# A change to a kernel

A Trainium2 kernel in Tile. Each change is traced through the code before it is run; then its result is given, and at the end why.

## The inputs

From the reference program:

~~~python
D_MODEL = 1024
BATCH = 1
SEQ = 512
DEPTH = 2
N_EVEN = (DEPTH + 1) // 2
N_ODD = DEPTH // 2
BLOCK = 128
D_FF = 2816
EPS = 1e-6
SB_HEADS = 8
SB_HEAD_DIM = 64
SB_WIDTH = SB_HEADS * SB_HEAD_DIM
SG_GROUPS = 8
SG_GROUP_DIM = 64
SG_WIDTH = SG_GROUPS * SG_GROUP_DIM
SG_CHUNK = 128
EVEN_IN = 3 * SB_WIDTH + 2 * SG_WIDTH
EVEN_MIX = SB_WIDTH + SG_WIDTH
MLA_HEADS = 16
MLA_NOPE = 64
MLA_ROPE = 32
MLA_QK = MLA_NOPE + MLA_ROPE
MLA_V = 64
MLA_Q_LORA = 512
MLA_KV_LORA = 256
MLA_IN = MLA_Q_LORA + MLA_KV_LORA + MLA_ROPE
MLA_MIX = MLA_HEADS * MLA_V
ROPE_THETA = 10000.0
MEM_TOKENS = 256
MEM_HEADS = 4
MEM_HEAD_DIM = D_MODEL // MEM_HEADS
kernel_name = 'hybrid_sb_gmlp_mla_macaron_trunk'
~~~

The reference program's inputs, by name, type and shape:

~~~text
x: float32 [1, 512, 1024]
mem: float32 [1, 256, 1024]
positions: int32 [1, 512]
ffn_pre_norm: float32 [2, 1024]
ffn_pre_w_gu: float32 [2, 1024, 5632]
ffn_pre_w_down: float32 [2, 2816, 1024]
mix_norm: float32 [2, 1024]
sbg_w_in: float32 [1, 1024, 2560]
sgu_ln_gain: float32 [1, 512]
sgu_ln_bias: float32 [1, 512]
sgu_w: float32 [1, 8, 128, 128]
sgu_b: float32 [1, 8, 128]
sbg_w_out: float32 [1, 1024, 1024]
mla_w_in: float32 [1, 1024, 800]
mla_q_lora_gain: float32 [1, 512]
mla_kv_lora_gain: float32 [1, 256]
mla_w_uq: float32 [1, 512, 1536]
mla_w_ukv: float32 [1, 256, 2048]
mla_q_gain: float32 [1, 96]
mla_k_gain: float32 [1, 96]
mla_w_out: float32 [1, 1024, 1024]
xmem_norm: float32 [2, 1024]
xmem_mem_norm: float32 [2, 1024]
xmem_wq: float32 [2, 1024, 1024]
xmem_wkv: float32 [2, 1024, 2048]
xmem_q_gain: float32 [2, 256]
xmem_k_gain: float32 [2, 256]
xmem_wo: float32 [2, 1024, 1024]
ffn_post_norm: float32 [2, 1024]
ffn_post_w_gu: float32 [2, 1024, 5632]
ffn_post_w_down: float32 [2, 2816, 1024]
~~~

## The kernel

This version passes the check below. Parts that the changes do not touch are left out, as marked.

~~~python
from contextlib import ExitStack
import concourse.bass as bass
import concourse.tile as tile
from concourse import mybir
from concourse.masks import make_identity
F32 = mybir.dt.float32
F32R = mybir.dt.float32r
I32 = mybir.dt.int32
AF = mybir.ActivationFunctionType
ALU = mybir.AluOpType
AX = mybir.AxisListType
P = 128
D = 1024
S = 512
KT = D // P
NT = S // P
FF = 2816
NFF = FF // P
EPS = 1e-6
M = 256
MT = M // P
class Trunk:
    def __init__(self, ctx, tc, a, stop=None):
        self.tc, self.nc, self.a, self.stop = tc, tc.nc, a, stop
        nc = self.nc
        self.uid = 0
        e = ctx.enter_context
        self.cp = e(tc.tile_pool(name="const", bufs=1))
        self.xp = e(tc.tile_pool(name="xres", bufs=1))
        self.wr = e(tc.tile_pool(name="wraw", bufs=5))
        self.ws = e(tc.tile_pool(name="wsplit", bufs=4))
        self.hp = e(tc.tile_pool(name="hsplit", bufs=1))
        self.sp = e(tc.tile_pool(name="small", bufs=2))
        self.pA = e(tc.tile_pool(name="psA", bufs=2, space=bass.MemoryType.PSUM))
        self.constants()
    def nm(self, s):
        self.uid += 1
        return f"{s}_{self.uid}"
    def t(self, pool, shape, tag, dt=F32, bufs=None):
        kw = {} if bufs is None else {"bufs": bufs}
        return pool.tile(shape, dt, tag=tag, name=self.nm(tag), **kw)
    def constants(self):
        nc, cp, a = self.nc, self.cp, self.a
        self.gc = self.t(cp, [P, 10, KT], "gc")
        nc.sync.dma_start(out=self.gc, in_=a["gcols"])
        self.first = self.gran(a["w_gu0"][0], KT, P, lo="dve") if self.stop in (None, 1) else None
        self.x = [self.t(self.xp, [P, S], f"x{f}") for f in range(KT)]
        for f in range(KT):
            nc.sync.dma_start(out=self.x[f], in_=a["xT"][f])
        self.ident = self.t(cp, [P, P], "ident")
        make_identity(nc, self.ident)
        self.ones = self.t(cp, [P, P], "ones")
        nc.vector.memset(self.ones, 1.0)
        self.rbc = self.t(cp, [P, S], "rbc")
    def split(self, hi, lo, src, eng_hi="act", eng_lo="dve"):
        nc = self.nc
        if eng_hi == "act":
            nc.scalar.copy(out=hi, in_=src)
        else:
            nc.vector.tensor_copy(out=hi, in_=src)
        e = nc.vector if eng_lo == "dve" else nc.gpsimd
        e.tensor_tensor(out=lo, in0=src, in1=hi.bitcast(F32), op=ALU.subtract)
    def gran(self, src, kt, cols, lo="pool"):
        nc = self.nc
        raw = self.t(self.wr, [P, kt * cols], "wr")
        nc.sync.dma_start(out=raw, in_=src)
        hi = self.t(self.ws, [P, kt * cols], "wh", F32R)
        lo_ = self.t(self.ws, [P, kt * cols], "wl", F32R)
        self.split(hi, lo_, raw, "act", lo)
        r = lambda z: z.rearrange("p (k c) -> p k c", k=kt)
        return r(hi), r(lo_)
    def mm3(self, out, A, B, start, stop):
        mm = self.nc.tensor.matmul
        mm(out, lhsT=A[0], rhs=B[0], start=start, stop=False, skip_group_check=True)
        mm(out, lhsT=A[0], rhs=B[1], start=False, stop=False, skip_group_check=True)
        mm(out, lhsT=A[1], rhs=B[0], start=False, stop=stop, skip_group_check=True)
    def rsqrt(self, ssq, n, scale, eps, shape=None):
        nc, sp = self.nc, self.sp
        v = self.t(sp, [P, n], "rs_v", bufs=3)
        nc.vector.tensor_scalar(out=v, in0=ssq, scalar1=scale, scalar2=eps, op0=ALU.mult, op1=ALU.add)
        y = self.t(sp, [P, n], "rs_y", bufs=3)
        nc.vector.tensor_scalar(out=y.bitcast(I32), in0=v.bitcast(I32), scalar1=-0.5, scalar2=float(0x5F3759DF),
                                op0=ALU.mult, op1=ALU.add)
        u = self.t(sp, [P, n], "rs_u", bufs=2)
        for _ in range(3):
            nc.vector.tensor_tensor(out=u, in0=y, in1=y, op=ALU.mult)
            nc.vector.scalar_tensor_tensor(out=u, in0=u, scalar=-0.5, in1=v, op0=ALU.mult, op1=ALU.mult)
            nc.vector.scalar_tensor_tensor(out=y, in0=u, scalar=1.5, in1=y, op0=ALU.add, op1=ALU.mult)
        return y
    def prep(self, g, f):
        nc = self.nc
        if f == 0:
            self.hh, self.hl = [], []
        hh = self.t(self.hp, [P, S], f"hh{f}", F32R)
        hl = self.t(self.hp, [P, S], f"hl{f}", F32R)
        col = self.gc[:, g, f:f + 1]
        nc.scalar.activation(out=hh, in_=self.x[f], func=AF.Copy, scale=col)
        nc.vector.scalar_tensor_tensor(out=hl, in0=self.x[f], scalar=col, in1=hh.bitcast(F32),
                                       op0=ALU.mult, op1=ALU.subtract)
        self.hh.append(hh)
        self.hl.append(hl)
    def squares(self, f):
        nc = self.nc
        if f == 0:
            self.sqs = self.t(self.sp, [P, S], "sqs", bufs=1)
            nc.scalar.activation(out=self.sqs, in_=self.x[f], func=AF.Square)
        else:
            q = self.t(self.sp, [P, S], "sq", bufs=2)
            nc.scalar.activation(out=q, in_=self.x[f], func=AF.Square)
            nc.vector.tensor_tensor(out=self.sqs, in0=self.sqs, in1=q, op=ALU.add)
    def stats(self, pp, tag, bufs=None, bc=False):
        nc = self.nc
        ps = self.t(pp, [P, S], tag, bufs=bufs)
        for t in range(NT):
            nc.tensor.matmul(ps[:, t:t + 1], lhsT=self.sqs[:, t * P:(t + 1) * P], rhs=self.ones[:, 0:1],
                             start=(t == 0), stop=(t == NT - 1), skip_group_check=True)
        y = self.rsqrt(ps[:, 0:NT], NT, 1.0 / D, EPS)
        self.rc = self.t(self.sp, [P, NT], "rc", bufs=2)
        nc.vector.tensor_copy(out=self.rc, in_=y)
        if not bc:
            return
        dg = self.t(self.sp, [P, NT, P], "dg", bufs=1)
        for t in range(NT):
            nc.vector.tensor_scalar(out=dg[:, t, :], in0=self.ident, scalar1=self.rc[:, t:t + 1], scalar2=None,
                                    op0=ALU.mult)
        ps = self.t(pp, [P, S], tag, bufs=bufs)
        for t in range(NT):
            nc.tensor.matmul(ps[:, t * P:(t + 1) * P], lhsT=self.ones, rhs=dg[:, t, :],
                             start=(t == 0), stop=(t == NT - 1), skip_group_check=True)
        nc.scalar.copy(out=self.rbc, in_=ps)
    def psA(self, shape=None):
        return self.t(self.pA, shape or [P, S], "A")
    @staticmethod
    def run_all(steps):
        for _ in steps:
            pass
    def out_half(self, ps, w, src, kh, first):
        wh, wl = self.gran(w, 4, 256)
        for m in range(2):
            for k in range(4):
                c = slice(m * P, (m + 1) * P)
                self.mm3(ps[m], (wh[:, k, c], wl[:, k, c]), src[4 * kh + k], first and k == 0, not first and k == 3)
                yield
    def out_proj(self, pp, tag, w, src, order, g, begun=None):
        nc = self.nc
        for mp in range(4):
            if begun and mp in begun:
                ps = begun[mp]
            else:
                ps = [self.psA() if mp in (0, 3) else self.t(pp, [P, S], tag) for _ in range(2)]
                self.run_all(self.out_half(ps, w[mp * 2 + order[0]], src, order[0], True))
            self.run_all(self.out_half(ps, w[mp * 2 + order[1]], src, order[1], False))
            for m in range(2):
                f = mp * 2 + m
                nc.vector.tensor_tensor(out=self.x[f], in0=self.x[f], in1=ps[m], op=ALU.add)
                self.prep(g, f)
            for m in range(2):
                self.squares(mp * 2 + m)
    def ffn(self, w_gu, w_dn, g_next, out=None):
        nc, tc = self.nc, self.tc
        with tc.tile_pool(name=self.nm("ffn"), bufs=1) as fp, \
                tc.tile_pool(name=self.nm("ffps"), bufs=5, space=bass.MemoryType.PSUM) as pp:
            H = NFF // 2
            for half in range(2):
                acts = []
                for j in range(H):
                    jj = half * H + j
                    pg = self.t(pp, [P, S], "mm")
                    pu = self.t(pp, [P, S], "mm")
                    for ps, w in ((pg, w_gu[jj]), (pu, w_gu[NFF + jj])):
                        wh, wl = self.first or self.gran(w, KT, P)
# ... lines 172 to 174 left out
                    if jj == 0:
                        self.stats(pp, "st", 1, True)
                    t1 = self.t(fp, [P, S], "t1", bufs=2)
                    t2 = self.t(fp, [P, S], "t2", bufs=2)
# ... lines 179 to 186 left out
                for m in range(KT):
                    ps = self.psA()
                    for k0, nk in ((0, 6), (6, 5)):
                        wh, wl = self.gran(w_dn[half * KT + m, :, k0 * P:(k0 + nk) * P], nk, P)
                        for k in range(nk):
                            self.mm3(ps, (wh[:, k, :], wl[:, k, :]), acts[k0 + k], k0 + k == 0, k0 + k == H - 1)
                    nc.vector.scalar_tensor_tensor(out=self.x[m], in0=ps, scalar=0.5, in1=self.x[m],
                                                   op0=ALU.mult, op1=ALU.add)
                    if half == 1:
                        if g_next is not None:
# ... lines 197 to 200 left out
    def tok_chunk(self, pp, tag, grans):
        ps = [self.t(pp, [P, 2, 256], tag, bufs=4) for _ in range(NT // 2)]
        for hf in range(2):
            wh, wl = self.gran(grans[hf], 4, 256)
            for k in range(4):
                kk = hf * 4 + k
                for t in range(NT):
                    c = slice(t * P, (t + 1) * P)
                    self.mm3(ps[t // 2][:, t % 2, :], (self.hh[kk][:, c], self.hl[kk][:, c]),
                             (wh[:, k, :], wl[:, k, :]), kk == 0 and t % 2 == 0, kk == KT - 1)
        return ps
    def even(self):
        nc, tc, a = self.nc, self.tc, self.a
        with ExitStack() as outer:
            op = outer.enter_context(tc.tile_pool(name="evo", bufs=1))
# ... lines 216 to 218 left out
            with tc.tile_pool(name="sgu", bufs=1) as p, \
                    tc.tile_pool(name="sgups", bufs=1, space=bass.MemoryType.PSUM) as pp:
                self.sgu(p, pp, v, og)
            with tc.tile_pool(name="sb", bufs=1) as p, \
                    tc.tile_pool(name="sbps", bufs=5, space=bass.MemoryType.PSUM) as pp:
# ... lines 224 to 232 left out
        for dst, src in ((lg, "sgu_lg"), (lb, "sgu_lb"), (sb, "sgu_b"), (wt, "sgu_wT")):
# ... lines 234 to 241 left out
        st = self.t(p, [P, NT, 6], "bnst")
# ... lines 243 to 246 left out
        for dst, c0 in ((g, 0), (u, 2)):
# ... lines 248 to 283 left out
    def stick(self, p, pp, v, ob, src):
        nc, a = self.nc, self.a
        AT = {1: (0, 0), 3: (0, 384), 2: (1, 0), 0: (2, 0)}
        BLK = ((1, 3), (2,), (0,))
        UW = (512, 256, 512)
        W = tuple(S - j * P for j in range(NT))
# ... lines 290 to 300 left out
        def strict(z, u):
            d = z.rearrange("p (b c) -> p b c", c=P)
            d = d[:, 0:4:3, :] if u == 0 else d[:, 0:1, :]
            nc.vector.tensor_tensor(out=d, in0=d, in1=neg[:, None, :].to_broadcast(list(d.shape)), op=ALU.add)
        def proj(qk, pr, s):
            ps = self.psA()
            wh, wl = self.gran(a["sbg_w_qk"][s * 4 + pr], KT, P, lo="dve")
# ... lines 308 to 319 left out
        qk = [[] for _ in range(4)]
        begun = {}
        def filler():
            for pr in range(1, 4):
                for s in range(2):
                    yield from proj(qk[pr], pr, s)
            for mp in range(2):
                begun[mp] = [self.psA() if mp == 0 else self.t(pp, [P, S], "z") for _ in range(2)]
                yield from self.out_half(begun[mp], a["sbg_w_out"][mp * 2 + 1], src, 1, True)
        fill = filler()
        def take(n):
            for _ in range(n):
                next(fill, None)
        def scores(h):
            q, k_ = qk[h // 2]
            r = slice(h % 2 * 64, h % 2 * 64 + 64)
            st = []
            for u in range(3):
                z = self.t(pp, [P, S], "z")
                n = UW[u]
                for i, j in enumerate(BLK[u]):
                    c = slice(j * P, (j + 1) * P)
                    o = AT[j][1]
                    self.mm3(z[:, o:o + W[j]], (k_[0][r, c], k_[1][r, c]), (q[0][r, j * P:], q[1][r, j * P:]),
                             i == 0, False)
                x1 = self.t(p, [P, n], f"t1{u}", bufs=2)
                x2 = self.t(p, [P, n], f"t2{u}", bufs=2)
                xh = self.t(p, [P, n], f"th{u}", F32R, bufs=2)
                xl = self.t(p, [P, n], f"tl{u}", F32R, bufs=2)
                z = z[:, 0:n]
                strict(z, u)
                nc.scalar.activation(out=x1, in_=z, func=AF.Abs)
                nc.scalar.activation(out=x1, in_=x1, func=AF.Exp, scale=-1.0)
                nc.scalar.activation(out=x1, in_=x1, func=AF.Ln, bias=1.0)
                nc.vector.scalar_tensor_tensor(out=x2, in0=z, scalar=0.0, in1=x1, op0=ALU.max, op1=ALU.add)
                self.split(xh, xl, x2, "dve", "dve")
                st.append((z, x2, (xh, xl)))
            return st
        def weights(st):
            for u in range(3):
                z, x2, _ = st[u]
                todo = [(j, jj) for j in BLK[u] for jj in range(j, NT)]
                for i, (j, jj) in enumerate(todo):
                    src, so = AT[jj]
                    o = AT[j][1] + (jj - j) * P
                    for e in range(2):
                        nc.tensor.matmul(z[:, o:o + W[jj]], lhsT=negU if jj == j else negO,
                                         rhs=st[src][2][e][:, so:so + W[jj]], start=False,
                                         stop=(i == len(todo) - 1 and e == 1), skip_group_check=True)
                nc.scalar.activation(out=x2, in_=z, func=AF.Exp)
        def values(h, st):
            if h % 2 == 0:
                self.av = self.t(pp, [P, S], "av", bufs=1)
            r = slice(h % 2 * 64, h % 2 * 64 + 64)
            for j in range(NT):
                u, o = AT[j]
                nc.tensor.matmul(self.av[r, j * P:], lhsT=v[:, j, h * 64:(h + 1) * 64], rhs=st[u][1][:, o:o + W[j]],
                                 start=(j == 0), stop=(j == NT - 1), skip_group_check=True)
            if h % 2 == 1:
                self.split(*ob[h // 2], self.av, "act", "dve")
# ... lines 380 to 384 left out
        old = None
# ... lines 386 to 396 left out
    def rope_tables(self, p, op):
        nc, a = self.nc, self.a
        n = NT * 16
        T = lambda tag: self.t(p, [P, n], tag)
# ... lines 401 to 403 left out
        for dst, src in ((pos, "pos"), (inv, "inv_freq"), (rg, "rope_gain")):
# ... lines 405 to 411 left out
        ts, stt = nc.vector.tensor_scalar, nc.vector.scalar_tensor_tensor
        tmp = T("rtmp")
        def digit(out, src, unit):
            m = 1.5 * 2.0 ** 23 * unit
            ts(out=out, in0=src, scalar1=m, scalar2=None, op0=ALU.add)
            ts(out=out, in0=out, scalar1=-m, scalar2=None, op0=ALU.add)
        C = (6.283203125, -1.7814338207244873e-05, -3.4824552130885422e-09)
        k, kh, km, kl = T("rk0"), T("rkh"), T("rkm"), T("rkl")
        def sub(c, d):
            stt(out=r, in0=d, scalar=-C[c], in1=r, op0=ALU.mult, op1=ALU.add)
        ts(out=k, in0=r, scalar1=0.15915494309189535, scalar2=None, op0=ALU.mult)
        digit(kh, k, 2.0 ** 24)
        stt(out=tmp, in0=kh, scalar=-1.0, in1=k, op0=ALU.mult, op1=ALU.add)
        digit(km, tmp, 2.0 ** 12)
        stt(out=tmp, in0=km, scalar=-1.0, in1=tmp, op0=ALU.mult, op1=ALU.add)
        digit(kl, tmp, 1.0)
        for c, d in ((0, kh), (0, km), (1, kh), (0, kl), (1, km), (1, kl), (2, kh), (2, km), (2, kl)):
            sub(c, d)
        ts(out=k, in0=r, scalar1=0.15915494309189535, scalar2=None, op0=ALU.mult)
        digit(kl, k, 1.0)
        for c in range(3):
            sub(c, kl)
        ts(out=r, in0=r, scalar1=3.1415925, scalar2=-3.1415925, op0=ALU.min, op1=ALU.max)
        ab = T("rab")
        stt(out=ab, in0=r, scalar=-1.0, in1=r, op0=ALU.mult, op1=ALU.max)
        ts(out=ab, in0=ab, scalar1=-1.0, scalar2=1.5707963267948966, op0=ALU.mult, op1=ALU.add)
        sin, cos = T("rsin"), T("rcos")
        nc.scalar.activation(out=sin, in_=r, func=AF.Sin)
        nc.scalar.activation(out=cos, in_=ab, func=AF.Sin)
        out = []
        for w in range(2):
            tb = {}
            for nm, half, tri in (("c1", 0, cos), ("s2", 1, sin), ("s1", 0, sin), ("c2", 1, cos)):
                z = self.t(op, [P, NT, 16], f"rt{w}{nm}")
                for t in range(NT):
                    nc.vector.tensor_tensor(out=z[:, t, :], in0=tri[:, t * 16:(t + 1) * 16], in1=rg[:, 2 * w + half, :],
                                            op=ALU.mult)
                tb[nm] = z
            out.append(tb)
        return out
    def mla(self):
        nc, tc, a = self.nc, self.tc, self.a
        H = 16
        with ExitStack() as outer:
            op = outer.enter_context(tc.tile_pool(name="mlo", bufs=1))
            with tc.tile_pool(name="rope", bufs=1) as p:
                tq, tk = self.rope_tables(p, op)
            lg = self.t(op, [P, 6], "lorag")
            gk2 = self.t(op, [96, 2], "gqk2")
            for dst, src in ((lg, "lora_gain"), (gk2, "qk_gain")):
                nc.sync.dma_start(out=dst, in_=a[src])
            gqk = self.t(op, [96, 1], "gqk1")
            nc.vector.tensor_tensor(out=gqk, in0=gk2[:, 0:1], in1=gk2[:, 1:2], op=ALU.mult)
            neg = self.t(op, [P, P], "cneg")
            nc.gpsimd.memset(neg, 0.0)
            nc.gpsimd.affine_select(out=neg, in_=neg, pattern=[[-1, P]], compare_op=ALU.is_ge, fill=-1e30, base=0,
                                    channel_multiplier=1)
            cT = [(self.t(op, [P, S], f"ch{f}", F32R), self.t(op, [P, S], f"cl{f}", F32R)) for f in range(6)]
            krr = self.t(op, [P, NT, 32], "krr")
            skr = self.t(op, [P, NT], "skr")
            with tc.tile_pool(name="mli", bufs=1) as p, \
                    tc.tile_pool(name="mlips", bufs=4, space=bass.MemoryType.PSUM) as pp:
                self.mla_in(p, pp, cT, krr, skr, lg, tk)
            o = []
            with tc.tile_pool(name="mlal", bufs=1) as pl, tc.tile_pool(name="mla", bufs=1) as p, \
                    tc.tile_pool(name="mlaps", bufs=1, space=bass.MemoryType.PSUM) as pp:
                self.mla_attn(p, pl, pp, cT, krr, skr, gqk, neg, tq, o)
            with tc.tile_pool(name="mlops", bufs=4, space=bass.MemoryType.PSUM) as pp:
                self.out_proj(pp, "mm", a["mla_w_out"], o, (0, 1), 5)
    def lora(self, p, pp, c, n, ss, cT, lg, j0):
        nc = self.nc
        rs = self.rsqrt(ss, NT, 1.0 / n, EPS)
        for t in range(NT):
            nc.vector.tensor_scalar(out=c[:, t, :], in0=c[:, t, :], scalar1=rs[:, t:t + 1], scalar2=None, op0=ALU.mult)
        for f in range(n // P):
            ps = self.t(pp, [P, S], "tp", bufs=2)
            for t in range(NT):
                nc.tensor.transpose(out=ps[:, t * P:(t + 1) * P], in_=c[:, t, f * P:(f + 1) * P], identity=self.ident)
            hi, lo = cT[j0 + f]
            col = lg[:, j0 + f:j0 + f + 1]
# ... lines 492 to 494 left out
    def mla_in(self, p, pp, cT, krr, skr, lg, tk):
# ... lines 496 to 500 left out
        scr = self.t(p, [P, 512], "lscr")
        s1 = self.t(p, [P, NT], "ls1")
        s2 = self.t(p, [P, NT], "ls2")
        ps = [self.t(pp, [P, S], "mm") for _ in range(NT)]
        for g, (k0, nk) in enumerate(((0, 3), (3, 3), (6, 2))):
            wh, wl = self.gran(a["mla_w_inkv"][:, k0 * 288:(k0 + nk) * 288], nk, 288)
# ... lines 507 to 513 left out
        for t in range(NT):
            r = self.rc[:, t:t + 1]
            nc.scalar.activation(out=ckv[:, t, :], in_=ps[t][:, 0:256], func=AF.Copy, scale=r)
            nc.scalar.activation(out=kr[:, t, :], in_=ps[t][:, 256:288], func=AF.Copy, scale=r)
            nc.scalar.activation(out=scr[:, 0:256], in_=ckv[:, t, :], func=AF.Square, accum_out=s2[:, t:t + 1])
            nc.scalar.activation(out=scr[:, 0:32], in_=kr[:, t, :], func=AF.Square, accum_out=skr[:, t:t + 1])
        self.lora(p, pp, ckv, 256, s2, cT, lg, 4)
        tm = self.t(p, [P, NT, 16], "krt")
        for o, (x, y, op) in enumerate((("c1", "s2", ALU.subtract), ("s1", "c2", ALU.add))):
            oo = krr[:, :, o * 16:(o + 1) * 16]
            nc.vector.tensor_tensor(out=oo, in0=kr[:, :, 0:16], in1=tk[x], op=ALU.mult)
            nc.vector.tensor_tensor(out=tm, in0=kr[:, :, 16:32], in1=tk[y], op=ALU.mult)
            nc.vector.tensor_tensor(out=oo, in0=oo, in1=tm, op=op)
        for c in range(2):
            ps = self.tok_chunk(pp, "mm", [w[c * 2], w[c * 2 + 1]])
            for t in range(NT):
                nc.scalar.activation(out=cq[:, t, c * 256:(c + 1) * 256], in_=ps[t // 2][:, t % 2, :], func=AF.Copy,
                                     scale=self.rc[:, t:t + 1])
        for t in range(NT):
            nc.scalar.activation(out=scr, in_=cq[:, t, :], func=AF.Square, accum_out=s1[:, t:t + 1])
        self.lora(p, pp, cq, 512, s1, cT, lg, 0)
    def mla_attn(self, p, pl, pp, cT, krr, skr, gqk, neg, tq, o):
        nc, a = self.nc, self.a
        G = 4
        LEAD1, LEAD2, STEP = 5.2, 2.0, 2.7
        tt, ts = nc.vector.tensor_tensor, nc.vector.tensor_scalar
        def norms(st, w0, w1):
            ss = st["ss"]
            if w0 == 0:
                tt(out=ss[:, 0], in0=ss[:, 0], in1=skr[:, :, None].to_broadcast([P, NT, G]), op=ALU.add)
            y = self.rsqrt(ss[:, w0:w1].rearrange("p w t g -> p (w t g)"), (w1 - w0) * NT * G, 1.0 / 96, EPS)
            return y.rearrange("p (w t g) -> p w t g", t=NT, g=G)
        def knorm(st, y, eng):
            st["ks"] = ks = self.t(p, [P, NT, G, 96], "ks", bufs=2)
            by = lambda d: y[:, :, :, None].to_broadcast([P, NT, G, d])
            k4 = st["kvs"].rearrange("p t (g d) -> p t g d", g=G)[:, :, :, 0:64]
            eng.tensor_tensor(out=ks[:, :, :, 0:64], in0=k4, in1=by(64), op=ALU.mult)
            eng.tensor_tensor(out=ks[:, :, :, 64:96], in0=krr[:, :, None, :].to_broadcast([P, NT, G, 32]), in1=by(32),
                              op=ALU.mult)
        def proj_kv(st, g, t):
            if t == 0:
                st["wkv"] = self.gran(a["mla_w_ukv"][g], 2, 512)
                st["kvs"] = self.t(p, [P, NT, 512], "kvs", bufs=2)
                st["ss"] = self.t(p, [P, 2, NT, G], "ssqk", bufs=2)
            cs = slice(t * P, (t + 1) * P)
            ps = self.psA()
            wh, wl = st["wkv"]
            for k in range(2):
                self.mm3(ps, (cT[4 + k][0][:, cs], cT[4 + k][1][:, cs]), (wh[:, k, :], wl[:, k, :]), k == 0, k == 1)
            nc.scalar.copy(out=st["kvs"][:, t, :], in_=ps)
            s2 = self.t(p, [P, G, 64], "prk", bufs=1)
            nc.scalar.activation(out=s2, in_=ps.rearrange("p (g d) -> p g d", g=G)[:, :, 0:64], func=AF.Square)
            nc.vector.tensor_reduce(out=st["ss"][:, 0, t, :], in_=s2, axis=AX.X, op=ALU.add)
            if g == 0 and t == NT - 1:
                knorm(st, norms(st, 0, 1)[:, 0], nc.vector)
        def proj_q(st, g, t):
            if t == 0:
                st["wq"] = [self.gran(a["mla_w_uq"][2 * g + i], 2, 384) for i in range(2)]
                st["qs"] = self.t(p, [P, NT, G, 96], "qs", bufs=2)
            cs = slice(t * P, (t + 1) * P)
            qs, ss = st["qs"], st["ss"]
            ps = self.t(pp, [P, S], "lg", bufs=3) if g == 0 else self.psA()
            for k in range(4):
                wh, wl = st["wq"][k // 2]
                self.mm3(ps[:, 0:384], (cT[k][0][:, cs], cT[k][1][:, cs]), (wh[:, k % 2, :], wl[:, k % 2, :]),
                         k == 0, k == 3)
            nc.scalar.copy(out=qs[:, t].rearrange("p g d -> p (g d)"), in_=ps[:, 0:384])
            s1 = self.t(p, [P, G, 96], "prs", bufs=1)
            nc.scalar.activation(out=s1.rearrange("p g d -> p (g d)"), in_=ps[:, 0:384], func=AF.Square)
            nc.vector.tensor_reduce(out=ss[:, 1, t, :], in_=s1, axis=AX.X, op=ALU.add)
            if t < NT - 1:
                return
            y = norms(st, 1 if g == 0 else 0, 2)
            st["s"] = self.t(p, [P, NT, G], "sqr", bufs=2)
            ts(out=st["s"], in0=y[:, 0 if g == 0 else 1], scalar1=96 ** -0.5, scalar2=None, op0=ALU.mult)
            if g > 0:
                knorm(st, y[:, 0], nc.gpsimd)
            bc = lambda z: z[:, :, None, :].to_broadcast([P, NT, G, 16])
            q1, q2 = qs[:, :, :, 64:80], qs[:, :, :, 80:96]
            w = [self.t(p, [P, NT, G, 16], f"qr{i}", bufs=1) for i in range(3)]
            tt(out=w[0], in0=q1, in1=bc(tq["c1"]), op=ALU.mult)
            tt(out=w[1], in0=q1, in1=bc(tq["s1"]), op=ALU.mult)
            tt(out=w[2], in0=q2, in1=bc(tq["s2"]), op=ALU.mult)
            tt(out=q1, in0=w[0], in1=w[2], op=ALU.subtract)
            tt(out=w[2], in0=q2, in1=bc(tq["c2"]), op=ALU.mult)
            tt(out=q2, in0=w[1], in1=w[2], op=ALU.add)
        def turn(st, h):
            r = []
            for src, nm in ((st["qs"], "q"), (st["ks"], "k")):
                ps = self.t(pp, [P, S], "pt", bufs=2)
                for t in range(NT):
                    nc.tensor.transpose(out=ps[0:96, t * P:(t + 1) * P], in_=src[:, t, h, :], identity=self.ident)
                hi = self.t(p, [96, S], f"{nm}Th", F32R, bufs=2)
                lo = self.t(p, [96, S], f"{nm}Tl", F32R, bufs=2)
                z = ps[0:96, :]
                if nm == "q":
                    self.split(hi, lo, z, "act", "dve")
                else:
                    nc.scalar.activation(out=hi, in_=z, func=AF.Copy, scale=gqk)
                    nc.vector.scalar_tensor_tensor(out=lo, in0=z, scalar=gqk, in1=hi.bitcast(F32), op0=ALU.mult,
                                                   op1=ALU.subtract)
                r.append((hi, lo))
            return r
        QA = {3: (0, 0), 2: (1, 0), 0: (1, 384), 1: (2, 0)}
        KA = {0: (0, 0), 1: (1, 0), 3: (1, 384), 2: (2, 0)}
        gs = [{} for _ in range(4)]
        def filler():
            for g in range(1, 4):
                for t in range(NT):
                    proj_kv(gs[g], g, t)
                    yield 1.3
                for t in range(NT):
                    proj_q(gs[g], g, t)
                    yield 1.9
        fill = filler()
        debt = [0.0]
        def take(us):
            debt[0] += us
            while debt[0] > 0.0:
                c = next(fill, None)
                if c is None:
                    return
                debt[0] -= c
        def scores(n, qk):
            g, h = divmod(n, G)
            (qh, ql), (kh, kl) = qk
            pb = []
            nm = self.t(p, [P, NT], "anm", bufs=2)
            sm = self.t(p, [P, NT], "asm", bufs=2)
            s_ = gs[g]["s"]
            for u, blks in enumerate(((3,), (2, 0), (1,))):
                z = self.t(pp, [P, S], "lg", bufs=3)
                for x, i in enumerate(blks):
                    c0 = QA[i][1]
                    wd = (i + 1) * P
                    c = slice(i * P, wd)
                    self.mm3(z[:, c0:c0 + wd], (qh[:, c], ql[:, c]), (kh[:, 0:wd], kl[:, 0:wd]), x == 0, True)
                n_ = len(blks)
                d0 = QA[blks[0]][1] + blks[0] * P
                d = z[:, d0:d0 + n_ * P].rearrange("p (b c) -> p b c", c=P)
                tt(out=d, in0=d, in1=neg[:, None, :].to_broadcast([P, n_, P]), op=ALU.add)
                pt = self.t(pl, [P, 512 if u < 2 else 256], f"pb{u}", bufs=2)
                for i in blks:
                    c0 = QA[i][1]
                    wd = (i + 1) * P
                    nc.vector.tensor_reduce(out=nm[:, i:i + 1], in_=z[:, c0:c0 + wd], axis=AX.X, op=ALU.max, negate=True)
                ii = slice(blks[-1], blks[0] + 1, 2)
                tt(out=nm[:, ii], in0=nm[:, ii], in1=s_[:, ii, h], op=ALU.mult)
                for i in blks:
                    c0 = QA[i][1]
                    wd = (i + 1) * P
                    nc.scalar.activation(out=pt[:, c0:c0 + wd], in_=z[:, c0:c0 + wd], func=AF.Exp, scale=s_[:, i, h:h + 1],
                                         bias=nm[:, i:i + 1], accum_out=sm[:, i:i + 1])
                nc.vector.reciprocal(out=sm[:, ii], in_=sm[:, ii])
                for i in blks:
                    c0 = QA[i][1]
                    wd = (i + 1) * P
                    ts(out=pt[:, c0:c0 + wd], in0=pt[:, c0:c0 + wd], scalar1=sm[:, i:i + 1], scalar2=None, op0=ALU.mult)
                pb.append(pt)
            return pb
        def weights(pb):
            wT = []
            for u, blks in enumerate(((0,), (1, 3), (2,))):
                ps = self.t(pp, [P, S], "pt", bufs=2)
                for j in blks:
                    c0 = KA[j][1]
                    for i in range(j, NT):
                        uu, q0 = QA[i]
                        nc.tensor.transpose(out=ps[:, c0 + (i - j) * P:c0 + (i - j + 1) * P],
                                            in_=pb[uu][:, q0 + j * P:q0 + (j + 1) * P], identity=self.ident)
                wd = 512 if u < 2 else 256
                w = self.t(pl, [P, wd], f"wT{u}", bufs=2)
                if u < 2:
                    nc.scalar.copy(out=w, in_=ps[:, 0:wd])
                else:
                    nc.vector.tensor_copy(out=w, in_=ps[:, 0:wd])
                wT.append(w)
            return wT
        def values(n, wT):
            g, h = divmod(n, G)
            if n % 2 == 0:
                self.av = self.t(pp, [P, S], "av", bufs=1)
            r = slice((n % 2) * 64, (n % 2) * 64 + 64)
            for j in range(NT):
                u, c0 = KA[j]
                wd = S - j * P
                nc.tensor.matmul(self.av[r, j * P:], lhsT=gs[g]["kvs"][:, j, h * 128 + 64:(h + 1) * 128],
                                 rhs=wT[u][:, c0:c0 + wd], start=(j == 0), stop=(j == NT - 1), skip_group_check=True)
            if n % 2 == 1:
                f = n // 2
                hi = self.t(self.hp, [P, S], f"hh{f}", F32R)
                lo = self.t(self.hp, [P, S], f"hl{f}", F32R)
                self.split(hi, lo, self.av, "act", "dve")
                o.append((hi, lo))
        for t in range(NT):
            proj_kv(gs[0], 0, t)
        take(LEAD1)
        for t in range(NT):
            proj_q(gs[0], 0, t)
        take(LEAD2)
        qk = turn(gs[0], 0)
        old = None
        for n in range(16):
            pb = scores(n, qk)
            if old is not None:
                values(n - 1, old)
            if n < 15:
                st = gs[(n + 1) // G]
                while "s" not in st:
                    next(fill)
                qk = turn(st, (n + 1) % G)
            take(STEP)
            old = weights(pb)
        values(15, old)
    def xmem(self, l):
        nc, tc, a = self.nc, self.tc, self.a
        with ExitStack() as outer:
            e = outer.enter_context
            op = e(tc.tile_pool(name=self.nm("xo"), bufs=1))
            o = [(self.t(op, [P, S], f"oh{f}", F32R), self.t(op, [P, S], f"ol{f}", F32R)) for f in range(KT)]
            kT = [[(self.t(op, [P, M], f"kh{h}{d}", F32R), self.t(op, [P, M], f"kl{h}{d}", F32R)) for d in range(2)]
                  for h in range(4)]
            V = [(self.t(op, [P, MT, 256], f"vh{h}", F32R), self.t(op, [P, MT, 256], f"vl{h}", F32R)) for h in range(4)]
            gg = self.t(op, [P, 4], "gg")
            nc.sync.dma_start(out=gg, in_=a["xg"][l])
            gqk = self.t(op, [P, 2], "gqk")
            nc.vector.tensor_tensor(out=gqk, in0=gg[:, 0:2], in1=gg[:, 2:4], op=ALU.mult)
            with tc.tile_pool(name=self.nm("xkv"), bufs=1) as p, \
                    tc.tile_pool(name=self.nm("xkvps"), bufs=3, space=bass.MemoryType.PSUM) as pp:
                self.memkv(p, pp, l, kT, V, gqk)
            with tc.tile_pool(name=self.nm("xat"), bufs=1) as p, \
                    tc.tile_pool(name=self.nm("xatps"), bufs=6, space=bass.MemoryType.PSUM) as pp:
                self.memattn(p, pp, l, o, kT, V)
                self.out_proj(pp, "at", a["xmem_wo"][l], o, (0, 1), 8 + l)
    def memkv(self, p, pp, l, kT, V, gqk):
# ... lines 749 to 751 left out
        for f in range(KT):
# ... lines 753 to 760 left out
            if f == 0:
                nc.scalar.activation(out=sq, in_=raw, func=AF.Square)
            else:
                nc.scalar.activation(out=raw, in_=raw, func=AF.Square)
                nc.gpsimd.tensor_tensor(out=sq, in0=sq, in1=raw, op=ALU.add)
            mh.append(hi)
            ml.append(lo)
        rm = None
        fin = None
        for c in range(8):
            h = c // 2
            ps = self.t(pp, [P, MT, 256], "mm")
            for hf in range(2):
                wh, wl = self.gran(a["xmem_wkv"][l, c * 2 + hf], 4, 256, lo="dve")
                for k in range(4):
                    kk = hf * 4 + k
                    for m in range(MT):
                        cs = slice(m * P, (m + 1) * P)
                        self.mm3(ps[:, m, :], (mh[kk][:, cs], ml[kk][:, cs]), (wh[:, k, :], wl[:, k, :]),
                                 kk == 0 and m == 0, kk == KT - 1)
            if rm is None:
                st = self.t(pp, [P, S], "at")
                for m in range(MT):
                    nc.tensor.matmul(st[:, m:m + 1], lhsT=sq[:, m * P:(m + 1) * P], rhs=self.ones[:, 0:1],
                                     start=(m == 0), stop=(m == MT - 1), skip_group_check=True)
                y = self.rsqrt(st[:, 0:MT], MT, 1.0 / D, EPS)
                rm = self.t(p, [P, MT], "rm")
# ... lines 788 to 799 left out
            tk = self.t(p, [P, MT, 256], "tk", bufs=2)
            ss = self.t(p, [P, MT], "kss", bufs=2)
            scr = self.t(p, [P, 256], "kscr", bufs=2)
            for m in range(MT):
                nc.scalar.activation(out=tk[:, m, :], in_=ps[:, m, :], func=AF.Copy, scale=rm[:, m:m + 1])
                nc.scalar.activation(out=scr, in_=tk[:, m, :], func=AF.Square, accum_out=ss[:, m:m + 1])
            rk = self.rsqrt(ss, MT, 1.0 / 256, EPS)
            for m in range(MT):
                nc.vector.tensor_scalar(out=tk[:, m, :], in0=tk[:, m, :], scalar1=rk[:, m:m + 1], scalar2=None,
                                        op0=ALU.mult)
            def fin(tk=tk, h=h):
                for d in range(2):
                    pt = self.t(pp, [P, S], "at")
                    for m in range(MT):
                        nc.tensor.transpose(out=pt[:, m * P:(m + 1) * P], in_=tk[:, m, d * P:(d + 1) * P],
                                            identity=self.ident)
                    hi, lo = kT[h][d]
                    col = gqk[:, d:d + 1]
                    nc.scalar.activation(out=hi, in_=pt[:, 0:M], func=AF.Copy, scale=col)
                    nc.vector.scalar_tensor_tensor(out=lo, in0=pt[:, 0:M], scalar=col, in1=hi.bitcast(F32),
                                                   op0=ALU.mult, op1=ALU.subtract)
    def memattn(self, p, pp, l, o, kT, V):
        nc, a = self.nc, self.a
        def proj(h, d):
            ps = self.psA()
            wh, wl = self.gran(a["xmem_wq"][l, 2 * h + d], KT, P)
            for k in range(KT):
                self.mm3(ps, (wh[:, k, :], wl[:, k, :]), (self.hh[k], self.hl[k]), k == 0, k == KT - 1)
            hi = self.t(p, [P, S], f"qh{d}", F32R, bufs=2)
            lo = self.t(p, [P, S], f"ql{d}", F32R, bufs=2)
            self.split(hi, lo, ps, "act", "dve")
            sq = self.t(p, [P, S], f"qs{d}")
            nc.scalar.activation(out=sq, in_=ps, func=AF.Square)
            return (hi, lo), sq
        rc2 = self.t(p, [P, NT], "rc2")
        nc.vector.tensor_tensor(out=rc2, in0=self.rc, in1=self.rc, op=ALU.mult)
        nxt = [proj(0, 0), proj(0, 1)]
        for h in range(4):
            q, qs = zip(*nxt)
            nxt = []
            st = self.t(pp, [P, S], "at")
            nc.vector.tensor_tensor(out=qs[0], in0=qs[0], in1=qs[1], op=ALU.add)
            for t in range(NT):
                nc.tensor.matmul(st[:, t:t + 1], lhsT=qs[0][:, t * P:(t + 1) * P], rhs=self.ones[:, 0:1],
                                 start=(t == 0), stop=(t == NT - 1), skip_group_check=True)
            w = self.t(p, [P, NT], "qw", bufs=2)
# ... lines 846 to 888 left out
    def dump(self):
        for f in range(KT):
            self.nc.sync.dma_start(out=self.a["out"][f], in_=self.x[f])
# ... lines 892 to 908 left out
def build(tc, a, stop=None):
    with ExitStack() as ctx:
        Trunk(ctx, tc, a, stop).run()
def _layouts(i):
    import numpy as np
    A = lambda z: np.ascontiguousarray(z)
    def grans(w, nk, nc):
        K, N = w.shape
        r = w.reshape(K // (P * nk), nk, P, N // nc, nc)
        return A(r.transpose(3, 0, 2, 1, 4).reshape(-1, P, nk * nc))
    def cols(v):
        return v.reshape(-1, P).T
# ... lines 921 to 923 left out
    norms = [i["ffn_pre_norm"], i["mix_norm"], i["xmem_norm"], i["xmem_mem_norm"], i["ffn_post_norm"]]
# ... lines 925 to 958 left out
def kernel(**inputs):
# ... lines 960 to 964 left out
    a = {k: nc.dram_tensor(f"in_{k}", v.shape, mybir.dt.from_np(v.dtype), kind="ExternalInput").ap()
         for k, v in arrays.items()}
    a["out"] = nc.dram_tensor("out", (KT, P, S), F32, kind="ExternalOutput").ap()
# ... lines 968 to 972 left out
~~~

## The check

Each version is built for the chip and then run in the instruction-level simulator with its race detector on. The run must end, and the outputs must be finite and agree with the reference within bounds. A version can fail by a data race, a semaphore race, a deadlock, NaN or inf, wrong values, a read of memory that it has not written, or a refusal by the build. The simulator fills memory that was never written with NaN and refuses most reads of bytes that still belong to an earlier tile. Tile gives a tile its slot at its first write; tiles of one tag take their slots in the order in which the code first writes them, while other ready work may be reordered; a deadlock over slots is found when the kernel is built. The race detector takes semaphore waits and drains, with what follows from them, as order. Queue order serves between TensorE's matmuls and transposes, except in the row-tile case below; on another engine it does not order a compute instruction's write after an earlier compute instruction's read, whatever the distance. It also counts as data races, when nothing orders them, two engines on one PSUM bank and 32-partition quadrant, reads included; two matmuls from different row tiles of one tiling mode into one bank and quadrant; and two Pool instructions in which different Q7 cores both read or both write the same 16 partitions, the cores being counted from each operand's start partition. A wait on an engine's compute instruction covers its earlier compute instructions. Most reads of SBUF or PSUM bytes last written under another tensor's name are refused, padding included.

## Change 1, to the kernel above

~~~diff
--- before.py
+++ after.py
@@ -33,6 +33,8 @@
         self.sp = e(tc.tile_pool(name="small", bufs=2))
         self.pA = e(tc.tile_pool(name="psA", bufs=2, space=bass.MemoryType.PSUM))
         self.constants()
+    def queued(self):
+        return self.tc.issue_after(self.pe.ins)
     def nm(self, s):
         self.uid += 1
         return f"{s}_{self.uid}"
@@ -73,7 +75,7 @@
         mm = self.nc.tensor.matmul
         mm(out, lhsT=A[0], rhs=B[0], start=start, stop=False, skip_group_check=True)
         mm(out, lhsT=A[0], rhs=B[1], start=False, stop=False, skip_group_check=True)
-        mm(out, lhsT=A[1], rhs=B[0], start=False, stop=stop, skip_group_check=True)
+        self.pe = mm(out, lhsT=A[1], rhs=B[0], start=False, stop=stop, skip_group_check=True)
     def rsqrt(self, ssq, n, scale, eps, shape=None):
         nc, sp = self.nc, self.sp
         v = self.t(sp, [P, n], "rs_v", bufs=3)
@@ -535,7 +537,8 @@
     def mla_attn(self, p, pl, pp, cT, krr, skr, gqk, neg, tq, o):
         nc, a = self.nc, self.a
         G = 4
-        LEAD1, LEAD2, STEP = 5.2, 2.0, 2.7
+        LEAD1, LEAD2, STEP = 5.2, 2.0, 3.6
+        KENG = nc.vector
         tt, ts = nc.vector.tensor_tensor, nc.vector.tensor_scalar
         def norms(st, w0, w1):
             ss = st["ss"]
@@ -543,35 +546,49 @@
                 tt(out=ss[:, 0], in0=ss[:, 0], in1=skr[:, :, None].to_broadcast([P, NT, G]), op=ALU.add)
             y = self.rsqrt(ss[:, w0:w1].rearrange("p w t g -> p (w t g)"), (w1 - w0) * NT * G, 1.0 / 96, EPS)
             return y.rearrange("p (w t g) -> p w t g", t=NT, g=G)
+        def qscale(st, y):
+            st["s"] = self.t(p, [P, NT, G], "sqr", bufs=2)
+            ts(out=st["s"], in0=y, scalar1=96 ** -0.5, scalar2=None, op0=ALU.mult)
         def knorm(st, y, eng):
             st["ks"] = ks = self.t(p, [P, NT, G, 96], "ks", bufs=2)
             by = lambda d: y[:, :, :, None].to_broadcast([P, NT, G, d])
-            k4 = st["kvs"].rearrange("p t (g d) -> p t g d", g=G)[:, :, :, 0:64]
-            eng.tensor_tensor(out=ks[:, :, :, 0:64], in0=k4, in1=by(64), op=ALU.mult)
+            eng.tensor_tensor(out=ks[:, :, :, 0:64], in0=st["kn"], in1=by(64), op=ALU.mult)
             eng.tensor_tensor(out=ks[:, :, :, 64:96], in0=krr[:, :, None, :].to_broadcast([P, NT, G, 32]), in1=by(32),
                               op=ALU.mult)
         def proj_kv(st, g, t):
             if t == 0:
                 st["wkv"] = self.gran(a["mla_w_ukv"][g], 2, 512)
-                st["kvs"] = self.t(p, [P, NT, 512], "kvs", bufs=2)
-                st["ss"] = self.t(p, [P, 2, NT, G], "ssqk", bufs=2)
+                st["v"] = self.t(p, [P, NT, G, 64], "vs", bufs=3)
+                st["kn"] = self.t(p, [P, NT, G, 64], "kn", bufs=1)
+                if g == 0:
+                    st["ss"] = self.t(p, [P, 2, NT, G], "ssqk", bufs=2)
             cs = slice(t * P, (t + 1) * P)
             ps = self.psA()
             wh, wl = st["wkv"]
             for k in range(2):
                 self.mm3(ps, (cT[4 + k][0][:, cs], cT[4 + k][1][:, cs]), (wh[:, k, :], wl[:, k, :]), k == 0, k == 1)
-            nc.scalar.copy(out=st["kvs"][:, t, :], in_=ps)
+            z = ps.rearrange("p (g d) -> p g d", g=G)
+            nc.scalar.copy(out=st["kn"][:, t], in_=z[:, :, 0:64])
+            nc.scalar.copy(out=st["v"][:, t], in_=z[:, :, 64:128])
             s2 = self.t(p, [P, G, 64], "prk", bufs=1)
-            nc.scalar.activation(out=s2, in_=ps.rearrange("p (g d) -> p g d", g=G)[:, :, 0:64], func=AF.Square)
+            nc.scalar.activation(out=s2, in_=z[:, :, 0:64], func=AF.Square)
             nc.vector.tensor_reduce(out=st["ss"][:, 0, t, :], in_=s2, axis=AX.X, op=ALU.add)
-            if g == 0 and t == NT - 1:
+            if t < NT - 1:
+                return
+            if g == 0:
                 knorm(st, norms(st, 0, 1)[:, 0], nc.vector)
+            else:
+                y = norms(st, 0, 2)
+                qscale(st, y[:, 1])
+                knorm(st, y[:, 0], KENG)
         def proj_q(st, g, t):
             if t == 0:
                 st["wq"] = [self.gran(a["mla_w_uq"][2 * g + i], 2, 384) for i in range(2)]
                 st["qs"] = self.t(p, [P, NT, G, 96], "qs", bufs=2)
+                if g > 0:
+                    st["ss"] = self.t(p, [P, 2, NT, G], "ssqk", bufs=2)
             cs = slice(t * P, (t + 1) * P)
-            qs, ss = st["qs"], st["ss"]
+            qs = st["qs"]
             ps = self.t(pp, [P, S], "lg", bufs=3) if g == 0 else self.psA()
             for k in range(4):
                 wh, wl = st["wq"][k // 2]
@@ -580,14 +597,11 @@
             nc.scalar.copy(out=qs[:, t].rearrange("p g d -> p (g d)"), in_=ps[:, 0:384])
             s1 = self.t(p, [P, G, 96], "prs", bufs=1)
             nc.scalar.activation(out=s1.rearrange("p g d -> p (g d)"), in_=ps[:, 0:384], func=AF.Square)
-            nc.vector.tensor_reduce(out=ss[:, 1, t, :], in_=s1, axis=AX.X, op=ALU.add)
+            nc.vector.tensor_reduce(out=st["ss"][:, 1, t, :], in_=s1, axis=AX.X, op=ALU.add)
             if t < NT - 1:
                 return
-            y = norms(st, 1 if g == 0 else 0, 2)
-            st["s"] = self.t(p, [P, NT, G], "sqr", bufs=2)
-            ts(out=st["s"], in0=y[:, 0 if g == 0 else 1], scalar1=96 ** -0.5, scalar2=None, op0=ALU.mult)
-            if g > 0:
-                knorm(st, y[:, 0], nc.gpsimd)
+            if g == 0:
+                qscale(st, norms(st, 1, 2)[:, 0])
             bc = lambda z: z[:, :, None, :].to_broadcast([P, NT, G, 16])
             q1, q2 = qs[:, :, :, 64:80], qs[:, :, :, 80:96]
             w = [self.t(p, [P, NT, G, 16], f"qr{i}", bufs=1) for i in range(3)]
@@ -602,7 +616,7 @@
             for src, nm in ((st["qs"], "q"), (st["ks"], "k")):
                 ps = self.t(pp, [P, S], "pt", bufs=2)
                 for t in range(NT):
-                    nc.tensor.transpose(out=ps[0:96, t * P:(t + 1) * P], in_=src[:, t, h, :], identity=self.ident)
+                    self.pe = nc.tensor.transpose(out=ps[0:96, t * P:(t + 1) * P], in_=src[:, t, h, :], identity=self.ident)
                 hi = self.t(p, [96, S], f"{nm}Th", F32R, bufs=2)
                 lo = self.t(p, [96, S], f"{nm}Tl", F32R, bufs=2)
                 z = ps[0:96, :]
@@ -620,17 +634,21 @@
         def filler():
             for g in range(1, 4):
                 for t in range(NT):
+                    proj_q(gs[g], g, t)
+                    yield 1.9
+                for t in range(NT):
                     proj_kv(gs[g], g, t)
                     yield 1.3
-                for t in range(NT):
-                    proj_q(gs[g], g, t)
-                    yield 1.9
         fill = filler()
         debt = [0.0]
-        def take(us):
+        def take(us, queue=True):
             debt[0] += us
             while debt[0] > 0.0:
-                c = next(fill, None)
+                if queue:
+                    with self.queued():
+                        c = next(fill, None)
+                else:
+                    c = next(fill, None)
                 if c is None:
                     return
                 debt[0] -= c
@@ -670,17 +688,17 @@
                     wd = (i + 1) * P
                     ts(out=pt[:, c0:c0 + wd], in0=pt[:, c0:c0 + wd], scalar1=sm[:, i:i + 1], scalar2=None, op0=ALU.mult)
                 pb.append(pt)
-            return pb
-        def weights(pb):
+            return pb, z[:, 256:512]
+        def weights(pb, half):
             wT = []
             for u, blks in enumerate(((0,), (1, 3), (2,))):
-                ps = self.t(pp, [P, S], "pt", bufs=2)
+                ps = self.t(pp, [P, S], "pt", bufs=2) if u < 2 else half
                 for j in blks:
                     c0 = KA[j][1]
                     for i in range(j, NT):
                         uu, q0 = QA[i]
-                        nc.tensor.transpose(out=ps[:, c0 + (i - j) * P:c0 + (i - j + 1) * P],
-                                            in_=pb[uu][:, q0 + j * P:q0 + (j + 1) * P], identity=self.ident)
+                        self.pe = nc.tensor.transpose(out=ps[:, c0 + (i - j) * P:c0 + (i - j + 1) * P],
+                                                      in_=pb[uu][:, q0 + j * P:q0 + (j + 1) * P], identity=self.ident)
                 wd = 512 if u < 2 else 256
                 w = self.t(pl, [P, wd], f"wT{u}", bufs=2)
                 if u < 2:
@@ -697,8 +715,8 @@
             for j in range(NT):
                 u, c0 = KA[j]
                 wd = S - j * P
-                nc.tensor.matmul(self.av[r, j * P:], lhsT=gs[g]["kvs"][:, j, h * 128 + 64:(h + 1) * 128],
-                                 rhs=wT[u][:, c0:c0 + wd], start=(j == 0), stop=(j == NT - 1), skip_group_check=True)
+                self.pe = nc.tensor.matmul(self.av[r, j * P:], lhsT=gs[g]["v"][:, j, h, :],
+                                           rhs=wT[u][:, c0:c0 + wd], start=(j == 0), stop=(j == NT - 1), skip_group_check=True)
             if n % 2 == 1:
                 f = n // 2
                 hi = self.t(self.hp, [P, S], f"hh{f}", F32R)
@@ -707,23 +725,27 @@
                 o.append((hi, lo))
         for t in range(NT):
             proj_kv(gs[0], 0, t)
-        take(LEAD1)
         for t in range(NT):
             proj_q(gs[0], 0, t)
-        take(LEAD2)
+        take(LEAD2, False)
         qk = turn(gs[0], 0)
         old = None
         for n in range(16):
-            pb = scores(n, qk)
+            with self.queued():
+                pb = scores(n, qk)
             if old is not None:
-                values(n - 1, old)
+                with self.queued():
+                    values(n - 1, old)
             if n < 15:
                 st = gs[(n + 1) // G]
                 while "s" not in st:
-                    next(fill)
-                qk = turn(st, (n + 1) % G)
+                    with self.queued():
+                        next(fill)
+                with self.queued():
+                    qk = turn(st, (n + 1) % G)
             take(STEP)
-            old = weights(pb)
+            with self.queued():
+                old = weights(*pb)
         values(15, old)
     def xmem(self, l):
         nc, tc, a = self.nc, self.tc, self.a
~~~

### Trace

1. Hunks in order.
- New `queued()`, returning `tc.issue_after(self.pe.ins)`.
- `mm3` stores its third matmul in `self.pe`.
- `STEP` goes from 2.7 to 3.6, and `KENG = nc.vector` is added.
- `qscale` is new; `knorm` reads `st["kn"]`.
- `proj_kv`: `kvs` (2 slots) becomes `vs` (3) and `kn` (1). `ssqk` is created here only for g = 0. For g > 0 the norms, scale and `knorm` move here, to t = 3.
- `proj_q`: creates `ssqk` for g > 0; `norms(st, 1, 2)` stays for g = 0 only.
- `turn`, `weights` and `values` store `self.pe`.
- The filler runs q before kv, and `take` gains `queue`.
- `scores` also returns `z[:, 256:512]`, which `weights` uses for u = 2 in place of a third `pt` tile.
- `LEAD1`'s take is dropped, and the main loop is wrapped in `queued()`.

2. Space. One `kvs` slot held 4*512*4 = 8192 bytes, two 16384. `vs` is 4*4*64*4 = 4096 bytes, three 12288; `kn` adds 4096, giving 16384. SBUF does not change. PSUM is 2 (A) + 3 (lg) + 2 (pt) + 1 (av) = 8 banks, unchanged.

3. Does the k/v split keep the layout? The old v was columns `h * 128 + 64:(h + 1) * 128`. The new `z = ps.rearrange("p (g d) -> p g d", g=G)` has d = 128; 0:64 goes to `kn` and 64:128 to `vs`. `values` reads `st["v"][:, j, h, :]`, 128 by 64, the same elements. All four t are copied before `s` exists for g > 0, and before the loop for g = 0. ScalarE reads PSUM and writes SBUF, which is legal.

4. Norms. For g = 0, `norms(st, 0, 1)` adds `skr` once and `norms(st, 1, 2)` does not, so `[:, 0]` is q. For g > 0, `proj_q` writes `ss[:, 1, t]` at its four trips and `proj_kv` writes `ss[:, 0, t]`. At kv t = 3, `norms(st, 0, 2)` finds every entry written; `y[:, 1]` scales q and `y[:, 0]` scales k. The 2*4*4 = 32 columns agree with `(w1 - w0) * NT * G`. Is `st["ss"]` present when kv reads it? The filler runs `proj_q` first, and g = 0 creates it in `proj_kv`. Both are covered.

5. Does `s` now promise less than before? It is set at kv t = 3, in the same step as `ks` (`qscale` then `knorm`, no yield between). `qs` and its rotation are complete at q t = 3, earlier. After `while "s" not in st`, `turn` has both sources.

6. Slots against filler progress. A group costs 4*1.9 + 4*1.3 = 12.8. A step runs once the taken total exceeds the cost before it. The total after iteration n's take is 2 + 3.6(n+1).
- `qs(2)`: cost before it is 12.8; the total at n = 2 is also 12.8, so it runs at n = 2 or 3, depending on rounding. The last reader of `qs(0)` is `turn(gs[0], 3)`, written in iteration 2 before `take`. Either case is in order.
- `qs(3)`: 25.6; n = 5 gives 23.6 and n = 6 gives 27.2. The last reader of `qs(1)` is turn 7, in iteration 6 before `take`. It fits exactly.
- `ks(2)` and `sqr(2)`: 24.3, at n = 6; turn 3 and scores 3 come earlier. `ks(3)` and `sqr(3)`: 37.1, n = 9 gives 38.0; turn 7 (n = 6) and scores 7 precede.
- `vs(3)`: 33.2, at n = 8; `values(3)` is written at n = 4.
- `kn(g+1)` follows `knorm(g)`, which ends the preceding kv group.
- `ssqk(g+2)` follows the norms of group g.

7. Can the `while` loop pull the filler past these points? `s(1)` costs 11.5 against 12.8 taken before iteration 3's turn; `s(2)` 24.3 against 27.2 at n = 7; `s(3)` 37.1 against 41.6 at n = 11. The loop makes no extra trips and `next(fill)` does not meet an exhausted generator. At the end `take` returns on `None`.

8. The shared bank. The last u in `scores` has blks (1,), `QA[1] = (2, 0)`, wd = 256, so only columns 0:256 of that `lg` tile are used. `KA[2] = (2, 0)` sends i = 2, 3 to half columns 0:128 and 128:256, that is bank columns 256:512. Both ranges are written before `ps[:, 0:wd]` is copied, under the same tile name. The u = 2 transposes read `pb[1]` and `pb[0]`, not `pb[2]`: could they write while VectorE or ScalarE still reads columns 0:256? That would be a `PSUM_COLLISION`; the Trainium skill's PSUM page counts one bank and quadrant whatever the columns. Here both views are of one tile, and Tile serializes any same-bank pair of two engines within a tensor, so the transposes wait for the exps and reductions on z.

9. Do the transposes disturb an accumulation? The z group has received all its matmuls, and nothing adds to it afterwards. The Trainium skill states on its PSUM page that clearing `has_written` touches bits, not data. Scores have K = 96 and transposes K = 128, both from partition 0; the z readers also separate them.

10. Is z held too long? Its release comes after `weights(n)`, and the next `lg` tile is written in `scores(n+1)`, after it in the code. `proj_q` for g > 0 uses `psA`. `pt` now takes two tiles per `weights` and two per `turn`, each read before the next.

11. Can the new edges close a cycle? `self.pe.ins` is read when each `with` is entered, so each edge runs from a later TensorE instruction to an earlier one in code order. The data and slot waits of steps 6 and 10 also point backwards. `self.pe` is set by `mm3` in `proj_kv(gs[0], 0, t)` before any use. Resuming the generator inside the `with` traces its instructions there; ScalarE, VectorE and DMA work gets no edge. Cycle-free.

12. `knorm` on VectorE removes the Pool instructions, so no Q7 overlap arises. Its operands are SBUF tiles from partition 0. `wh`/`wl` have 4 slots: wkv(0), wq(0) twice, then wq(1) twice is five, and the fifth reuses wkv(0)'s slot, whose readers were all written earlier. Lines left out of `mla_in` and `lora` feed `cT` and `skr` unchanged.

13. Weighing: no fault followed. The riskiest access is the u = 2 transposes into the upper half of the live `lg` bank, closed by same-bank serialization within one tile; next is `qs(3)`, closed by `turn` standing before `take(STEP)`. The forecast is that the version passes.

Verdict before the run: it passes the check (chance of passing: 88 in 100).

### Result

The version passed the check.

## Why change 1 passed

A near version deadlocked:

~~~text
DeadlockException: Deadlock detected!
Tile wh_2559_14083 (needed by I-14085, InstTensorCopy from kernel.py::60) is waiting for a slot of tag 'wh' of pool 'wsplit' (bufs=4); all of that tag's slots are held by wh_2279_12941, wh_2282_12947, wh_2341_13201, wh_2556_14053.
Tile qs_2284_12951 (needed by I-12966, InstTensorCopy from kernel.py::597) is waiting for a slot of tag 'qs' of pool 'mla' (bufs=2); all of that tag's slots are held by qs_2104_12202, qs_2182_12529.
[cut]
~~~

From that version to this one:

~~~diff
--- before.py
+++ after.py
@@ -538,5 +538,5 @@
         nc, a = self.nc, self.a
         G = 4
-        LEAD1, LEAD2, STEP = 5.2, 6, 4.2
+        LEAD1, LEAD2, STEP = 5.2, 2.0, 3.6
         KENG = nc.vector
         tt, ts = nc.vector.tensor_tensor, nc.vector.tensor_scalar
@@ -689,9 +689,9 @@
                     ts(out=pt[:, c0:c0 + wd], in0=pt[:, c0:c0 + wd], scalar1=sm[:, i:i + 1], scalar2=None, op0=ALU.mult)
                 pb.append(pt)
-            return pb
-        def weights(pb):
+            return pb, z[:, 256:512]
+        def weights(pb, half):
             wT = []
             for u, blks in enumerate(((0,), (1, 3), (2,))):
-                ps = self.t(pp, [P, S], "pt", bufs=2)
+                ps = self.t(pp, [P, S], "pt", bufs=2) if u < 2 else half
                 for j in blks:
                     c0 = KA[j][1]
@@ -746,5 +746,5 @@
             take(STEP)
             with self.queued():
-                old = weights(pb)
+                old = weights(*pb)
         values(15, old)
     def xmem(self, l):
~~~

The place most easily broken is the `qs` ring: two slots, filled by the filler ahead of the transposes that empty them, with `issue_after` fixing TensorE order. `LEAD1, LEAD2, STEP = 5.2, 2.0, 3.6` keeps it right. Two groups cost 25.6; the total is 23.6 at n = 5 and 27.2 at n = 6. So the first group-3 `proj_q` is written in iteration 6's `take(STEP)`, after turn 7, the last reader of group 1's `qs`.

With 6 and 4.2 the totals are 27.0 at n = 4 and 31.2 at n = 5. Trips t = 0, 1, 2 of group 3 (starting at 25.6, 27.5, 29.4) therefore precede turn 7. Their copies into `qs` wait for a slot, two `psA` tiles stay held, and the third trip's matmuls cannot start. Turn 7's transposes are queued behind those matmuls.

The message fits: `qs_2284` waits while `qs_2104` and `qs_2182` hold both slots. Likely these are groups 3, 1 and 2: the held `wh_2279` and `wh_2282` fit the two weight tiles made just before `qs_2284`. Group 2 was also early there, but by only one trip before turn 3, which two `psA` slots absorb. The rules come from the code and the slot message.

On a chip. No chip run of this version is shown, and a pass in the simulator leaves that open.

The trace in hindsight. Step 6 decided it, with `qs(3)` at 25.6 against 23.6 and 27.2; step 11 closed the cycle by relying on it. Recounted, only step 12 says too much: `knorm` on VectorE removes its own Pool instructions, but `gran` still runs its `lo` subtraction on Pool by its default `lo="pool"`, as before the change. Step 6 did not say how much slack there is: two `psA` tiles can absorb two early trips, and the third closes the cycle. The result settles the doubts over the shared `lg` bank, the new `vs`, `kn` and `ssqk` rings and the edges, for the simulator only. Step 12 leaned on left-out lines of `mla_in` and `lora`, saying only that they feed `cT` and `skr` unchanged.

When a software-pipelined filler's pace changes and TensorE order is pinned by added edges, compare cumulative cost with cumulative credit at each ring's reuse: for a ring that the copies out of PSUM fill, like `qs`, no more producer trips may precede the old slot's last reader than the PSUM ring can hold.
